# A change to a kernel

A Trainium2 kernel in Tile for eight cores. Each change is traced through the code before it is run; then its result is given, and at the end why.

## The inputs

From the reference program:

~~~python
D_MODEL = 1024
BATCH = 1
SEQ = 1024
DEPTH = 1
D_MIX = D_MODEL
RET_WIDTH = D_MIX // 2
RET_HEADS = 4
RET_HEAD_DIM = RET_WIDTH // RET_HEADS
RET_CHUNK = 128
ROPE_BASE = 10000.0
SSM_WIDTH = D_MIX - RET_WIDTH
SSM_GROUP = 16
SSM_GROUPS = SSM_WIDTH // SSM_GROUP
SSM_STATE = 64
DT_MIN = 1e-3
DT_MAX = 1e-1
D_FF = 4 * D_MODEL
NORM_EPS = 1e-6
IN_COLS = 4 * RET_WIDTH + SSM_WIDTH
kernel_name = "hymba_retnet_s5_sandwich_block"
_first_inputs = setup_float32
~~~

The reference program's inputs, by name, type and shape, before any split over the cores:

~~~text
x: bfloat16 [1, 1024, 1024]
norm_mix_pre: bfloat16 [1, 1024]
norm_mix_post: bfloat16 [1, 1024]
w_in: bfloat16 [1, 1024, 2560]
ret_gn_gain: bfloat16 [1, 512]
ssm_lambda_re: bfloat16 [1, 32, 64]
ssm_lambda_im: bfloat16 [1, 32, 64]
ssm_log_dt: bfloat16 [1, 32]
ssm_b_re: bfloat16 [1, 32, 64, 16]
ssm_b_im: bfloat16 [1, 32, 64, 16]
ssm_c_re: bfloat16 [1, 32, 16, 64]
ssm_c_im: bfloat16 [1, 32, 16, 64]
ssm_d: bfloat16 [1, 512]
w_glu: bfloat16 [1, 512, 1024]
w_out: bfloat16 [1, 1024, 1024]
norm_mlp_pre: bfloat16 [1, 1024]
norm_mlp_post: bfloat16 [1, 1024]
w_ff1: bfloat16 [1, 1024, 4096]
w_ff2: bfloat16 [1, 4096, 1024]
~~~

## The kernel

This version passes the check below. Parts that the changes do not touch are left out, as marked.

~~~python
import math
import ml_dtypes
import numpy as np
from concourse import bass, mybir
from concourse.masks import make_identity
from concourse.kernels.custom_comms.operand import DstId, remote_transfer
from concourse.libnrt import (
    TRN2_NUM_CORES_PER_NODE,
    PhysicalAddress,
    get_dma_mask_from_physical,
    logical_to_physical_core_id,
)
NODE = TRN2_NUM_CORES_PER_NODE
G8 = [list(range(8))]
BF = mybir.dt.bfloat16
F32 = mybir.dt.float32
ALU = mybir.AluOpType
ACTF = mybir.ActivationFunctionType
EPS = 1e-6
H = 4
NB = 64
NM = 9 + NB + 1
TWO_PI = 2.0 * math.pi
# ... lines 24 to 30 stand in the diff
        "ret_gn_gain": (None, QUAD),
        "ssm_lambda_re": (None, QUAD, None),
        "ssm_lambda_im": (None, QUAD, None),
        "ssm_log_dt": (None, QUAD),
        "ssm_b_re": (None, QUAD, None, None),
        "ssm_b_im": (None, QUAD, None, None),
        "ssm_c_re": (None, QUAD, None, None),
        "ssm_c_im": (None, QUAD, None, None),
        "ssm_d": (None, QUAD),
        "w_ff1": (None, None, QUAD),
        "w_ff2": (None, QUAD, None),
    }
def _core_constants():
    lg = np.log(1.0 - np.exp(np.linspace(math.log(1.0 / 32), math.log(1.0 / 512), H)))
    i = np.arange(128, dtype=np.float64)
    half = 64
    inv = 10000.0 ** (-np.arange(half, dtype=np.float32) / half)
    pos = np.arange(1024, dtype=np.float32)[:, None] * inv[None, :].astype(np.float32)
    rope = np.stack([np.cos(pos), np.sin(pos)], axis=1)
    rope = rope.reshape(2, 4, 128, 2, 64).transpose(0, 2, 1, 3, 4)
# ... lines 51 to 59 left out
    return out, np.ascontiguousarray(rope).astype(ml_dtypes.bfloat16)
def _shared_constants():
    p = np.arange(128)
    mult = np.concatenate([np.arange(9), 8 * np.arange(NB + 1)])
# ... lines 64 to 75 left out
def _masks(me, targets, per):
    taken, out = 0, []
    for t in targets:
# ... lines 79 to 83 left out
        out.append(m)
    return out
def _send(tcc, me, targets, per, sem, srcs, dsts):
    masks = _masks(me, targets, per)
    tr = []
    for t, m, s, d in zip(targets, masks, srcs, dsts):
        pa = PhysicalAddress.from_phys(t)
        tr.append(remote_transfer(dst_ids=[DstId(rid=pa.rid, pnc=pa.pnc)], dma_engine_mask=m,
                                  remote_sem=sem.sem, src=s, dst=d))
    tcc.remote_dma_fused(tr)
def kernel(tc, ins, outs):
    nc = tc.nc
    V, S, P, T = nc.vector, nc.scalar, nc.gpsimd, nc.tensor
# ... lines 97 to 100 left out
    sharedc = nc.inline_tensor(_shared_constants(), name="sharedc")
    x1d = nc.dram_tensor("x1d", [4, 32, 1024], BF)
    e4d = nc.dram_tensor("e4d", [4, 32, 4], F32)
    with tc.sbuf_pool(name="main", bufs=1) as mp:
        pse = tc.psum_pool(name="ps", bufs=1)
        psp, nbank = pse.__enter__(), 4
        ep = tc.sbuf_pool(name="early", bufs=1)
        sb = ep.__enter__()
        def st(shape, dt, name):
            return sb.tile(shape, dt, name=name)
        def mt_(shape, dt, name):
            return mp.tile(shape, dt, name=name)
        def ps(shape, dt, name):
            return psp.tile(shape, dt, name=name, tag="bank", bufs=nbank)
        def bank4(name):
            return psp.tile([128, 4, 512], F32, name=name, tag="quad", bufs=1)
        def dep(dma, gate):
            tc.add_manual_dep(dma.ins, gate.ins.name, mybir.DependencyInfo(mybir.DependencyClass.Sync, mybir.DependencyReason.DATA))
        man = tc.manual_schedule(engines={mybir.EngineType.PE, mybir.EngineType.Activation, mybir.EngineType.DVE, mybir.EngineType.Pool,
                                          mybir.EngineType.SP})
        man.__enter__()
        zero1 = st([128, 1], F32, "zero1")
        V.memset(zero1[:], 0.0)
        warm = mt_([128, 512], BF, "warm")
        V.memset(warm[:], 1.0)
        ones = mt_([128, 128], BF, "ones")
        V.memset(ones[:], 1.0)
        parr = st([4, 2, 2, 64], BF, "parr")
        ld = st([4, 2], BF, "ld")
        nc.sync.dma_start(out=ld[:], in_=ins["ssm_log_dt"][0].rearrange("(a b) -> a b", b=2))
# ... lines 131 to 137 stand in the diff
        ident = mt_([128, 128], BF, "ident")
        V.tensor_copy(out=ident[:], in_=identf)
        dum = st([128, 2], F32, "dum")
        S.activation(out=dum[:, 0:1], in_=zero1[:], func=ACTF.Exp)
        xT = st([128, 8, 512], BF, "xT")
        for h2 in range(2):
            nc.sync.dma_start_transpose(out=xT[:, 4 * h2:4 * h2 + 4], in_=ins["x"][0, :, 512 * h2:512 * h2 + 512])
        pida = nc.scalar.partition_id()
        jqa = pida % 4
        wsrc = ins["w_in"][0].rearrange("(kt p) (b h c) -> p kt b h c", p=128, b=5, h=4)
# ... lines 148 to 157 stand in the diff
        bri = st([128, 2, 4, 16], BF, "bri")
        P.dma_start(out=bri[:, 0], in_=ins["ssm_b_re"][0].rearrange("(a b) p c -> (b p) a c", b=2))
        P.dma_start(out=bri[:, 1], in_=ins["ssm_b_im"][0].rearrange("(a b) p c -> (b p) a c", b=2))
        cn = st([128, 2, 2, 64], BF, "cn")
        P.dma_start(out=cn[:, 0, 0], in_=ins["ssm_c_re"][0].rearrange("g c p -> (g c) p"))
        P.dma_start(out=cn[:, 1, 0], in_=ins["ssm_c_im"][0].rearrange("g c p -> (g c) p"))
        dsk = st([128, 1], BF, "dsk")
        P.dma_start(out=dsk[:], in_=ins["ssm_d"][0].rearrange("(c o) -> c o", o=1))
        pid = nc.sync.partition_id()
        jq = pid % 4
        cct = mt_([128, 134], F32, "cct")
        nc.sync.dma_start(out=cct[:], in_=corec[bass.ds(pid, 1), :, :].rearrange("r p f -> (r p) f"))
        rope = st([128, 4, 2, 64], BF, "rope")
        nc.sync.dma_start(out=rope[:], in_=ropec[bass.ds(pid // 4, 1)].rearrange("q p n t c -> (q p) n t c"))
        wqg = st([128, 2, 8, 128], BF, "wqg")
        nc.sync.dma_start(out=wqg[:, 0], in_=wslice(0, jq))
        nc.sync.dma_start(out=wqg[:, 1], in_=wslice(3, jq))
        gng = st([128, 128], BF, "gng")
        nc.sync.dma_start(out=gng[:], in_=ins["ret_gn_gain"][0].partition_broadcast(128))
        wg = mt_([128, 4, 1024], BF, "wg")
        wo = mt_([128, 8, 1024], BF, "wo")
        w1 = mt_([128, 8, 1024], BF, "w1")
        def rows(t, name, q):
            return nc.sync.dma_start(out=t[:, 2 * q:2 * q + 2], in_=ins[name][0, 256 * q:256 * q + 256].rearrange("(k p) c -> p k c", p=128))
        rows(wg, "w_glu", 0)
        rows(wg, "w_glu", 1)
        xo = mt_([128, 1024], BF, "xo")
        nc.sync.dma_start(out=xo[:], in_=ins["x"][0, bass.ds(jq * 128, 128), :])
        gpost = mt_([128, 1024], BF, "gpost")
        nc.sync.dma_start(out=gpost[:], in_=ins["norm_mix_post"][0].partition_broadcast(128))
        gpl = mt_([128, 256], BF, "gpl")
        gsrc = ins["norm_mlp_post"][0].rearrange("(b f) -> b f", b=4).unsqueeze(0).to_broadcast([32, 4, 256])
        nc.sync.dma_start(out=gpl[:], in_=gsrc)
        rows(wo, "w_out", 0)
        def warmup(n):
# ... lines 193 to 199 stand in the diff
        V.memset(Cx[:], 0.0)
        nhalf = mt_([128, 4], F32, "nhalf")
        P.memset(nhalf[:], -0.5)
        inb = mt_([128, 128], F32, "inb")
        P.memset(inb[:], 0.0)
        ins0 = mt_([128, 8], F32, "ins0")
        P.memset(ins0[:], 0.0)
        W = st([128, 2, 4, NB + 1], F32, "W")
        P.memset(W[:, :, :, 0], 0.0)
        mt = shct[:, 0:NM]
        mean4 = shct[:, NM:NM + 128]
        msg = st([128, 128], F32, "msg")
        msgs = st([128, 8], F32, "msgs")
        ym = mt_([128, 2, 4, 128], BF, "ym")
        hA = [mt_([128, 4, k1 - k0, 128], BF, "hA%d" % k0) for k0, k1 in HP]
        pr = mt_([128, 4, 1024], BF, "pr")
        fin = mt_([128, 4, 8, 256], BF, "fin")
        dt = st([4, 2], F32, "dt")
        S.activation(out=dt[:], in_=ld[:], func=ACTF.Exp)
        pr4 = st([4, 4, 2, 64], F32, "pr4")
        V.tensor_scalar(out=pr4[:, 2], in0=parr[:, 0], scalar1=-1e-4, scalar2=None, op0=ALU.min)
        V.tensor_copy(out=pr4[:, 3], in_=parr[:, 1])
        V.tensor_tensor(out=pr4[:, 0:2], in0=pr4[:, 2:4], in1=dt[:].unsqueeze(1).unsqueeze(3).to_broadcast([4, 2, 2, 64]), op=ALU.mult)
        pp_ps = ps([128, 16], F32, "pp_ps")
        for q in range(4):
            T.transpose(out=pp_ps[:, 4 * q:4 * q + 4], in_=pr4[:, q].rearrange("a b p -> a (b p)"), identity=identf[0:4, 0:4])
        gT_ps = ps([128, 2, 8], BF, "gT_ps")
        for q in range(2):
            T.transpose(out=gT_ps[:, q], in_=gr[:, q], identity=ident[0:8, 0:8])
        pp = st([128, 16], F32, "pp")
        V.tensor_copy(out=pp[:], in_=pp_ps[:])
        pa, pb, plr, pli = (pp[:, 4 * q:4 * q + 4] for q in range(4))
        ea = st([128, 4, 9], F32, "ea")
# ... lines 233 to 238 stand in the diff
        for kh in range(2):
            for n in range(4):
# ... lines 241 to 246 stand in the diff
        P.tensor_tensor(out=f[:, 0], in0=f[:, 0], in1=f[:, 1], op=ALU.add)
        D0 = st([128, 2, 4, NB + 1], F32, "D0")
        P.memset(D0[:], 0.0)
        Kb = st([128, 8, 128], BF, "Kb")
        P.memset(Kb[:], 0.0)
        xg = st([128, 8, 512], BF, "xg")
        def gain(k):
            if k % 2:
                S.activation(out=xg[:, k], in_=xT[:, k], func=ACTF.Copy, scale=gT[:, 0, k:k + 1])
            else:
                V.tensor_scalar(out=xg[:, k], in0=xT[:, k], scalar1=gT[:, 0, k:k + 1], scalar2=None, op0=ALU.mult)
        def angle_ops(t, k, act=False):
            c2 = TWO_PI - 6.28125
            turns = [
                lambda: S.activation(out=k, in_=t, func=ACTF.Copy, scale=1.0 / TWO_PI, bias=MAGIC),
                lambda: S.activation(out=k, in_=k, func=ACTF.Copy, bias=-MAGIC),
            ] if act else [
                lambda: V.tensor_scalar(out=k, in0=t, scalar1=1.0 / TWO_PI, scalar2=MAGIC, op0=ALU.mult, op1=ALU.add),
                lambda: V.tensor_scalar(out=k, in0=k, scalar1=MAGIC, scalar2=None, op0=ALU.subtract),
            ]
            return turns + [
                lambda: V.scalar_tensor_tensor(out=t, in0=k, scalar=-6.28125, in1=t, op0=ALU.mult, op1=ALU.add),
                lambda: V.scalar_tensor_tensor(out=t, in0=k, scalar=-c2, in1=t, op0=ALU.mult, op1=ALU.add),
            ]
        def table_ops(m0, m1, name):
# ... lines 272 to 276 left out
            ops = [lambda: V.tensor_tensor(out=th[:], in0=pb.unsqueeze(2).to_broadcast([128, 4, n]),
                                           in1=mt[:, m0:m1].unsqueeze(1).to_broadcast([128, 4, n]), op=ALU.mult)]
            ops += angle_ops(th[:], thk[:], act=(name == "b"))
            ops += [lambda: V.tensor_scalar(out=th[:], in0=th[:], scalar1=3.1415925, scalar2=-3.1415925, op0=ALU.min, op1=ALU.max)]
            def sines():
                S.activation(out=cs[:], in_=th[:], func=ACTF.Sin, scale=0.5)
                S.activation(out=sn[:], in_=th[:], func=ACTF.Sin)
            def cos0():
                if name == "b":
                    S.activation(out=cs[:], in_=cs[:], func=ACTF.Square)
                else:
                    V.tensor_tensor(out=cs[:], in0=cs[:], in1=cs[:], op=ALU.mult)
            def cos1():
                V.tensor_scalar(out=cs[:], in0=cs[:], scalar1=-2.0, scalar2=1.0, op0=ALU.mult, op1=ALU.add)
# ... lines 291 to 301 left out
        V.reciprocal(out=f[:, 1], in_=f[:, 0])
# ... lines 303 to 318 left out
        V.tensor_tensor(out=lp[:, 1], in0=ea[:], in1=sn9[:], op=ALU.mult)
# ... lines 320 to 322 left out
        V.tensor_tensor(out=lp[:, 0], in0=ea[:], in1=cs9[:], op=ALU.mult)
        dk = st([128, 2, 4, 8], F32, "dk")
        V.tensor_tensor(out=dk[:], in0=lp[:, 0:2, :, 1:9], in1=lp[:, 0:2, :, 0:8], op=ALU.subtract)
        P.tensor_tensor(out=f[:, 2], in0=plr, in1=f[:, 1], op=ALU.mult)
        P.tensor_tensor(out=f[:, 3], in0=pli, in1=f[:, 1], op=ALU.mult)
        ib = st([128, 4, 4, 16], F32, "ib")
        irb = f[:, 2].unsqueeze(2).to_broadcast([128, 4, 16])
        iib = f[:, 3].unsqueeze(2).to_broadcast([128, 4, 16])
        P.tensor_tensor(out=ib[:, 0], in0=bri[:, 0], in1=irb, op=ALU.mult)
        P.tensor_tensor(out=ib[:, 2], in0=bri[:, 1], in1=iib, op=ALU.mult)
        P.tensor_tensor(out=ib[:, 1], in0=bri[:, 1], in1=irb, op=ALU.mult)
        P.tensor_tensor(out=ib[:, 3], in0=bri[:, 0], in1=iib, op=ALU.mult)
        P.tensor_tensor(out=ib[:, 0], in0=ib[:, 0], in1=ib[:, 2], op=ALU.add)
        P.tensor_tensor(out=ib[:, 1], in0=ib[:, 1], in1=ib[:, 3], op=ALU.subtract)
        for ri in range(2):
            P.tensor_copy(out=cn[:, ri, 1], in_=cn[:, ri, 0])
        P.tensor_copy(out=D0[:, :, :, 1:NB + 1], in_=ea[:, :, 8:9].unsqueeze(1).to_broadcast([128, 2, 4, NB]))
        def kb(t, n, k0=0):
            return t[:, :, k0:k0 + n].rearrange("p g k -> p k g").unsqueeze(3).to_broadcast([128, n, 4, 16])
        def cb(t, n):
            return t.unsqueeze(1).to_broadcast([128, n, 4, 16])
        bt = st([128, 4, 8, 4, 16], F32, "bt")
        P.tensor_tensor(out=bt[:, 0], in0=kb(dk[:, 0], 8), in1=cb(ib[:, 0], 8), op=ALU.mult)
        ssn = st([128, 4], F32, "ssn")
# ... lines 347 to 357 stand in the diff
        cosb0()
        rq = st([128, 4], F32, "rq")
        rz = st([128, 4], F32, "rz")
# ... lines 361 to 375 stand in the diff
                S.copy(out=cst[hs[h2], ri], in_=ct_ps[hs[h2], ri].rearrange("p (g b c) -> p g b c", g=4, b=2)[:, :, h2, :])
        for h2 in range(2):
            for ri in range(2):
                S.activation(out=Cx[hs[h2], ri, 0, :, 16 * h2:16 * h2 + 16], in_=cst[hs[h2], ri], func=ACTF.Copy, scale=1.0 - 2 * ri)
        for n in range(4):
            S.activation(out=un[:, n], in_=pu[:, n], func=ACTF.Copy, scale=rn[:, n:n + 1])
        pk = ps([128, 4, 128], F32, "pk")
        pvv = ps([128, 4, 128], F32, "pvv")
        def proj(dst, w, ns):
            for n in ns:
                for k in range(8):
                    T.matmul(dst[:, n], lhsT=xg[:, k, 128 * n:128 * n + 128], rhs=w[:, k], start=(k == 0), stop=(k == 7))
        proj(pk, wkv[:, 0], (0, 1, 2))
        uT_ps = ps([128, 4, 128], BF, "uT_ps")
        for n in range(4):
            T.transpose(out=uT_ps[:, n], in_=un[:, n], identity=ident[:])
        uT = st([128, 512], BF, "uT")
        S.copy(out=uT[:], in_=uT_ps[:].rearrange("p a b -> p (a b)"))
        proj(pk, wkv[:, 0], (3,))
        Bv = Bx[:].rearrange("p r k (g b c) -> p r k g b c", g=4, b=2)
        for h2 in range(2):
            V.tensor_tensor(out=Bv[hs[h2], 0, :, :, h2, :], in0=bt[hs[h2], 0], in1=bt[hs[h2], 1], op=ALU.subtract)
        V.tensor_tensor(out=bt[:, 3], in0=kb(dk[:, 1], 8), in1=cb(ib[:, 0], 8), op=ALU.mult)
        for h2 in range(2):
            (P if h2 else V).tensor_tensor(out=Bv[hs[h2], 1, :, :, h2, :], in0=bt[hs[h2], 2], in1=bt[hs[h2], 3], op=ALU.add)
# ... lines 401 to 403 left out
        u3 = uT[:].rearrange("p (n t) -> p n t", t=8)
        def bt_part(ri):
            bp = ps([128, 8, 128], BF, "bp")
            for k in range(8):
                T.transpose(out=bp[:, k], in_=Bx[:, ri, k], identity=ident[:])
            S.copy(out=BT[:, ri, 4:8], in_=bp[:, 4:8])
            V.tensor_copy(out=BT[:, ri, 0:4], in_=bp[:, 0:4])
        def pv_part(ri):
            for t in range(8):
                for g in range(4):
                    sl = slice(32 * g, 32 * g + 32)
                    T.matmul(pvq[:, g, NB * ri:NB * ri + NB], lhsT=BT[sl, ri, 7 - t], rhs=u3[sl, :, t], start=(t == 0), stop=(t == 7),
                             tile_position=(32 * g, 0))
        xkv = st([128, 4, 2, 64], BF, "xkv")
        vn = st([128, 4, 128], BF, "vn")
        vz = st([128, 4, 128], BF, "vz")
        kr = st([128, 4, 2, 64], BF, "kr")
        ta = st([128, 4, 2, 64], BF, "ta")
        tb_ = st([128, 4, 2, 64], BF, "tb_")
        def rotate(src, dst):
            V.tensor_tensor(out=ta[:], in0=src[:], in1=rope[:, :, 0:1].to_broadcast([128, 4, 2, 64]), op=ALU.mult)
# ... lines 425 to 445 stand in the diff
        P.tensor_tensor(out=ctm[:, 1], in0=kb(lp[:, 1], 8, 1), in1=cb(cst[:, 1], 8), op=ALU.mult)
        P.tensor_tensor(out=ctm[:, 2], in0=kb(lp[:, 2], 8, 1), in1=cb(cst[:, 0], 8), op=ALU.mult)
        P.tensor_tensor(out=ctm[:, 3], in0=kb(lp[:, 0], 8, 1), in1=cb(cst[:, 1], 8), op=ALU.mult)
        def cx_part(ri, h2):
            P.tensor_tensor(out=Cx[hs[h2], ri, 1:9, :, 16 * h2:16 * h2 + 16], in0=ctm[hs[h2], 2 * ri], in1=ctm[hs[h2], 2 * ri + 1], op=ALU.subtract)
        ccx = tc.collective(replica_groups=G8, sems=17,
                            shared_outs=[inb[:], ins0[:], ym[:], *[t[:] for t in hA], pr[:], fin[:], x1d[:, :, :], e4d[:, :, :]])
        cc = ccx.__enter__()
        s_mss, s_msr, s_yr, s_ys, s_x1, *s_rest = cc.sems
        s_h, s_part, s_fin = s_rest[:3], s_rest[3:8], s_rest[8:]
        m1 = sb.tile([128, 2, 4, NB], F32, name="m1", tag="A1")
        m2 = sb.tile([128, 2, 4, NB], F32, name="m2", tag="A2")
        for r in range(2):
            V.tensor_tensor(out=m1[:, r], in0=csb[:, :, 1:1 + NB], in1=pv[:, r], op=ALU.mult)
            V.tensor_tensor(out=m2[:, r], in0=snb[:, :, 1:1 + NB], in1=pv[:, r], op=ALU.mult)
        V.tensor_tensor(out=W[:, 0, :, 1:], in0=m1[:, 0], in1=m2[:, 1], op=ALU.add)
        V.tensor_tensor(out=W[:, 1, :, 1:], in0=m1[:, 1], in1=m2[:, 0], op=ALU.subtract)
        Z = st([128, 2, 4, NB + 1], F32, "Z")
        def scan():
            V.tensor_tensor_scan(out=Z[:].rearrange("p a b c -> p (a b c)"), data0=D0[:].rearrange("p a b c -> p (a b c)"),
                                 data1=W[:].rearrange("p a b c -> p (a b c)"), initial=0.0, op0=ALU.mult, op1=ALU.add)
        scan()
        fz = st([128, 2, 2, 4], F32, "fz")
        cl = csb[:, :, NB].unsqueeze(1).to_broadcast([128, 2, 4])
        sl_ = snb[:, :, NB].unsqueeze(1).to_broadcast([128, 2, 4])
# ... lines 471 to 486 stand in the diff
                for ri in range(2):
                    T.matmul(kp[:, l], lhsT=Bx[:, ri, 4 * half + l], rhs=Cx[:, ri, 0].rearrange("p g c -> p (g c)"), start=(ri == 0), stop=(ri == 1))
# ... lines 489 to 499 stand in the diff
        gate = V.scalar_tensor_tensor(out=msg[:], in0=Rl[:, 2], scalar=g1, in1=sS[:, 3], op0=ALU.mult, op1=ALU.add)
        for arm, rank, phys in _arms(tc):
            if rank < 4:
                _send(cc, phys[rank], [phys[rank + 4]], 8, s_msr, [msg[:]], [inb[:]])
            else:
                cc.wait_inc(s_msr, 8, acquire=[inb[:]])
        for q in range(1, 4):
# ... lines 507 to 515 stand in the diff
        d2 = sb.tile([128, 2, 4, NB], F32, name="d2", tag="A2")
        sbt = st([128, 2, 4, NB], BF, "sbt")
        V.tensor_tensor(out=d1[:], in0=cd, in1=Z[:, :, :, 0:NB], op=ALU.mult)
        V.tensor_tensor(out=d2[:], in0=sd, in1=Z[:, :, :, 0:NB], op=ALU.mult)
# ... lines 520 to 558 stand in the diff
                dep(d, gate)
        for arm, rank, phys in _arms(tc):
# ... lines 561 to 587 stand in the diff
        for n in range(4):
# ... lines 589 to 604 stand in the diff
                dep(d, gate)
        for arm, rank, phys in _arms(tc):
            q, j = rank // 4, rank % 4
            _send(cc, phys[rank], phys[4 * q:4 * q + 4], 4, s_yr, [yrT[:, t] for t in range(4)], [ym[:, 0, j]] * 4)
        cc.wait_inc(s_yr, 16, acquire=[ym[:, 0]])
        pa_ = ps([128, 4, 128], F32, "pa_")
        for b in range(4):
            for i in range(4):
                T.matmul(pa_[:, b], lhsT=wg[:, i, 128 * b:128 * b + 128], rhs=ym[:, 1, i], start=(i == 0), stop=(i == 3))
        yg = mt_([128, 4, 128], BF, "yg")
        V.scalar_tensor_tensor(out=yg[:], in0=tb[:], scalar=1.0, in1=pa_[:], op0=ALU.add, op1=ALU.mult)
        ep.__exit__(None, None, None)
        pse.__exit__(None, None, None)
        psl = tc.psum_pool(name="psl", bufs=1, reuse_waits="tile")
        psp, nbank = psl.__enter__(), 8
        lpool = tc.sbuf_pool(name="late", bufs=1, reuse_waits="tile")
        sb = lpool.__enter__()
        w2 = st([128, 8, 1024], BF, "w2")
# ... lines 623 to 641 stand in the diff
        S.activation(out=mb[:, 1], in_=mx[1][:], func=ACTF.Copy, scale=rm[:])
        V.scalar_tensor_tensor(out=mb[:, 0], in0=mx[0][:], scalar=rm[:], in1=gpost[:, 0:512], op0=ALU.mult, op1=ALU.mult)
        V.tensor_tensor(out=x1[:, 0:512], in0=mb[:, 0], in1=xo[:, 0:512], op=ALU.add)
        V.tensor_tensor(out=mb[:, 1], in0=mb[:, 1], in1=gpost[:, 512:1024], op=ALU.mult)
        for pc, (k0, k1) in enumerate(HP):
            hT_ps = ps([128, 4, 128], BF, "hT_ps")
            for k in range(k0, k1):
                T.transpose(out=hT_ps[:, k - k0], in_=x1[:, 128 * k:128 * k + 128], identity=ident[:])
            for k in range(k0, k1):
                g = gT[:, 1, k:k + 1]
                if k % 2:
                    S.activation(out=hT[:, k], in_=hT_ps[:, k - k0], func=ACTF.Copy, scale=g)
                else:
                    V.tensor_scalar(out=hT[:, k], in0=hT_ps[:, k - k0], scalar1=g, scalar2=None, op0=ALU.mult)
            if pc == 0:
                V.tensor_tensor(out=x1[:, 512:1024], in0=mb[:, 1], in1=xo[:, 512:1024], op=ALU.add)
            for arm, rank, phys in _arms(tc):
# ... lines 659 to 661 left out
        warmup(8)
        for hh in range(2):
            S.activation(out=junk[:, hh], in_=x1[:, 512 * hh:512 * hh + 512], func=ACTF.Square, accum_out=ss[:, 2 + hh:3 + hh])
        e4 = st([128, 4], F32, "e4")
        V.tensor_tensor(out=e4[:, 0:1], in0=ss[:, 2:3], in1=ss[:, 3:4], op=ALU.add)
        V.tensor_scalar(out=e4[:, 0:1], in0=e4[:, 0:1], scalar1=1.0 / 1024, scalar2=EPS, op0=ALU.mult, op1=ALU.add)
        V.tensor_scalar(out=e4[:, 1:2], in0=e4[:, 0:1], scalar1=e4[:, 0:1], scalar2=EPS, op0=ALU.mult, op1=ALU.mult)
        e4b = st([128, 4], F32, "e4b")
        V.tensor_copy(out=e4b[:], in_=e4[:, 1:2].to_broadcast([128, 4]))
# ... lines 671 to 675 left out
        cc.wait_inc(s_x1, 32, acquire=[x1d[:, :, :], e4d[:, :, :]])
        gate = V.tensor_copy(out=e4b[0:1, 0:1], in_=hA[2][0:1, 0, 0, 0:1])
        for q in range(4):
            d = rows(w2, "w_ff2", q)
            if q == 0:
                dep(d, gate)
        x1l = st([128, 4, 256], BF, "x1l")
        e4l = st([128, 4], F32, "e4l")
        nc.sync.dma_start(out=x1l[:], in_=x1d[:, :, :].rearrange("t k (b f) -> (k b) t f", b=4))
        nc.sync.dma_start(out=e4l[:], in_=e4d[:, :, :].rearrange("t k b -> (k b) t"))
        Sel = st([128, 4, 32, 4], BF, "Sel")
        P.memset(Sel[:], 0.0)
        for b in range(4):
            P.tensor_copy(out=Sel[:, b, :, b], in_=shct[:, NM + 128:NM + 160])
        aT = st([128, 8, 512], BF, "aT")
        pf = [ps([128, 512], F32, "pf")[:] for _ in range(8)]
        for pc, (k0, k1) in enumerate(HP):
            for ft in range(8):
                for k in range(k0, k1):
                    T.matmul(pf[ft], lhsT=w1[:, k, 128 * ft:128 * ft + 128], rhs=hA[pc][:, :, k - k0], start=(k == 0), stop=(k == 7))
                if k1 == 8:
                    rl = sb.tile([128, 512], F32, name="rl", tag="rl", bufs=3)
                    S.activation(out=rl[:], in_=pf[ft], func=ACTF.Relu)
# ... lines 699 to 704 stand in the diff
                T.matmul(pm[:], lhsT=aT[:, ft, 128 * t:128 * t + 128], rhs=w2[:, ft, 512 * hh:512 * hh + 512],
# ... lines 706 to 712 stand in the diff
        def exchange(t, c0, c1, sem):
            for arm, rank, phys in _arms(tc):
                q, j = rank // 4, rank % 4
                _send(cc, phys[rank], phys[4 * q:4 * q + 4], 4, sem, [part[32 * r:32 * r + 32, t, c0:c1] for r in range(4)],
                      [pr[32 * j:32 * j + 32, t, c0:c1]] * 4)
            cc.wait_inc(sem, 16, acquire=[pr[:, t, c0:c1]])
        fst = {}
        def total(t, sm, b0, b1):
            for b in range(b0, b1):
                T.matmul(sm[:], lhsT=Sel[:, b].rearrange("p k b -> p (k b)"), rhs=pr[:, t, 256 * b:256 * b + 256],
                         start=(b == 0), stop=(b == 3))
        def weigh(t, sm):
            s2 = sb.tile([128, 2], F32, name="s2", tag="s2", bufs=2)
            om = sb.tile([128, 256], F32, name="om", tag="om", bufs=2)
            S.activation(out=junk[:, 0, 0:256], in_=sm[:], func=ACTF.Square, accum_out=s2[:, 0:1])
            V.tensor_tensor(out=om[:], in0=sm[:], in1=gpl[:], op=ALU.mult)
            fst[t] = (s2, om)
        def scale(t):
            s2, om = fst[t]
            ms = ps([128, 1], F32, "ms")
            T.matmul(ms[:], lhsT=mean4, rhs=s2[:, 0:1], start=True, stop=True)
            V.tensor_tensor(out=s2[:, 1:2], in0=ms[:], in1=e4l[:, t:t + 1], op=ALU.add)
            P.tensor_tensor(out=s2[:, 1:2], in0=s2[:, 1:2], in1=nhalf[:, 0:1], op=ALU.pow)
            V.scalar_tensor_tensor(out=fo[:, t], in0=om[:], scalar=s2[:, 1:2], in1=x1l[:, t], op0=ALU.mult, op1=ALU.add)
        def deliver(t):
            for arm, rank, phys in _arms(tc):
                _send(cc, phys[rank], [phys[0]], 8, s_fin[t], [fo[:, t]], [fin[:, t, rank]])
        def middle(t):
            def at(ft):
                if ft == 1:
                    sm = ps([128, 256], F32, "sm")
                    total(t, sm, 0, 4)
                    weigh(t, sm)
                if ft == 6:
                    scale(t)
# ... lines 748 to 753 left out
                deliver(t - 1)
        ffn2(3, 0)
        exchange(3, 0, 512, s_part[3])
        ffn2(3, 1, middle(2))
        exchange(3, 512, 1024, s_part[4])
        deliver(2)
        sm = ps([128, 256], F32, "sm")
        total(3, sm, 0, 4)
        weigh(3, sm)
        scale(3)
        deliver(3)
        for arm, rank, phys in _arms(tc):
            if rank == 0:
                for t in range(4):
                    cc.wait_inc(s_fin[t], 64, acquire=[fin[:, t]])
        od = out[0].rearrange("(q t j k) (b f) -> t q (k b) j f", q=2, t=4, j=4, b=4)
        pids = nc.sync.partition_id()
# ... lines 771 to 777 stand in the diff
        lpool.__exit__(None, None, None)
~~~

## The check

Each version is built for the chip and then run in the instruction-level simulator with its race detector on. The run must end, and the outputs must be finite and agree with the reference within bounds. A version can fail by a data race, a semaphore race, a deadlock, NaN or inf, wrong values, a read of memory that it has not written, or a refusal by the build. The simulator fills memory that was never written with NaN and refuses most reads of bytes that still belong to an earlier tile. Tile gives a tile its slot at its first write; tiles of one tag take their slots in the order in which the code first writes them, while other ready work may be reordered; a deadlock over slots is found when the kernel is built.

## Change 1, to the kernel above

~~~diff
--- before.py
+++ after.py
@@ -24,7 +24,7 @@
 MAGIC = 12582912.0
 QUAD = ("core_b", "hbm")
 HP = ((0, 2), (2, 4), (4, 8))
-GLUF = 4.0
+GLUF = 2.0
 def input_shard_spec():
     return {
         "x": (None, "core_a", None),
@@ -131,7 +131,7 @@
         nc.sync.dma_start(out=parr[:, 0], in_=ins["ssm_lambda_re"][0].rearrange("(a b) p -> a b p", b=2))
         nc.sync.dma_start(out=parr[:, 1], in_=ins["ssm_lambda_im"][0].rearrange("(a b) p -> a b p", b=2))
         shct = mt_([128, 234], F32, "shct")
-        nc.sync.dma_start(out=shct[:], in_=sharedc[:, :])
+        S.dma_start(out=shct[:], in_=sharedc[:, :])
         identf = mt_([128, 128], F32, "identf")
         make_identity(nc, identf[:])
         identf = identf[:]
@@ -148,10 +148,7 @@
         def wslice(b, jq):
             return wsrc[:, :, b, bass.ds(jq, 1), :].rearrange("p k h c -> p k (h c)")
         wu = st([128, 8, 128], BF, "wu")
-        S.dma_start(out=wu[:], in_=wslice(4, jqa))
         wkv = st([128, 2, 8, 128], BF, "wkv")
-        S.dma_start(out=wkv[:, 0], in_=wslice(1, jqa))
-        S.dma_start(out=wkv[:, 1], in_=wslice(2, jqa))
         gr = st([8, 2, 128], BF, "gr")
         P.dma_start(out=gr[:, 0], in_=ins["norm_mix_pre"][0].rearrange("(k p) -> k p", p=128))
         P.dma_start(out=gr[:, 1], in_=ins["norm_mlp_pre"][0].rearrange("(k p) -> k p", p=128))
@@ -193,7 +190,7 @@
             wps = ps([128, 512], F32, "wps")
             for _ in range(n):
                 T.matmul(wps[:], lhsT=ones[:], rhs=warm[:], start=True, stop=True)
-        warmup(9)
+        warmup(6)
         Bx = st([128, 2, 8, 128], BF, "Bx")
         Cx = st([128, 2, 9, 4, 32], BF, "Cx")
         V.memset(Bx[:], 0.0)
@@ -233,6 +230,9 @@
         V.tensor_tensor(out=ea[:], in0=pa.unsqueeze(2).to_broadcast([128, 4, 9]), in1=mt[:, 0:9].unsqueeze(1).to_broadcast([128, 4, 9]), op=ALU.mult)
         S.activation(out=ea[:], in_=ea[:], func=ACTF.Exp)
         S.activation(out=dum[:, 1:2], in_=ea[:, 0, 0:1], func=ACTF.Silu)
+        S.dma_start(out=wu[:], in_=wslice(4, jqa))
+        S.dma_start(out=wkv[:, 0], in_=wslice(1, jqa))
+        S.dma_start(out=wkv[:, 1], in_=wslice(2, jqa))
         gT = mt_([128, 2, 8], F32, "gT")
         V.tensor_copy(out=gT[:], in_=gT_ps[:])
         gram = bank4("gram")
@@ -241,6 +241,7 @@
                 for k in range(4 * kh, 4 * kh + 4):
                     xn = xT[:, k, 128 * n:128 * n + 128]
                     T.matmul(gram[:, n, 0:128], lhsT=xn, rhs=xn, start=(k == 0), stop=(k == 7))
+            warmup(3)
         f = st([128, 4, 4], F32, "f")
         P.tensor_tensor(out=f[:, 0], in0=plr, in1=plr, op=ALU.mult)
         P.tensor_tensor(out=f[:, 1], in0=pli, in1=pli, op=ALU.mult)
@@ -347,11 +348,10 @@
         gj = st([128, 128], BF, "gj")
         rn = st([128, 4], F32, "rn")
         for n in range(4):
-            V.tensor_tensor_reduce(out=gj[:], in0=gram[:, n, 0:128], in1=identf, scale=1.0, scalar=0.0, op0=ALU.mult, op1=ALU.add,
+            V.tensor_tensor_reduce(out=gj[:], in0=gram[:, n, 0:128], in1=identf, scale=1.0 / 1024, scalar=EPS, op0=ALU.mult, op1=ALU.add,
                                    accum_out=ssn[:, n:n + 1])
             if n % 2:
-                V.tensor_scalar(out=rn[:, n - 1:n + 1], in0=ssn[:, n - 1:n + 1], scalar1=1.0 / 1024, scalar2=EPS, op0=ALU.mult, op1=ALU.add)
-                P.tensor_tensor(out=rn[:, n - 1:n + 1], in0=rn[:, n - 1:n + 1], in1=nhalf[:, 0:2], op=ALU.pow)
+                P.tensor_tensor(out=rn[:, n - 1:n + 1], in0=ssn[:, n - 1:n + 1], in1=nhalf[:, 0:2], op=ALU.pow)
         V.tensor_tensor(out=bt[:, 1], in0=kb(dk[:, 1], 8), in1=cb(ib[:, 1], 8), op=ALU.mult)
         opsb[5]()
         sinesb()
@@ -361,15 +361,17 @@
         P.tensor_tensor(out=bt[:, 2], in0=kb(dk[:, 0], 8), in1=cb(ib[:, 1], 8), op=ALU.mult)
         P.tensor_tensor(out=rz[:], in0=rn[:], in1=rn[:], op=ALU.mult)
         P.tensor_tensor(out=rq[:], in0=rn[:], in1=cct[:, 129:130].to_broadcast([128, 4]), op=ALU.mult)
+        rq2 = st([128, 4], F32, "rq2")
+        P.tensor_tensor(out=rq2[:], in0=rq[:], in1=rq[:], op=ALU.mult)
+        ct_ps = ps([128, 2, 128], BF, "ct_ps")
+        for ri in range(2):
+            T.transpose(out=ct_ps[:, ri], in_=cn[:, ri].rearrange("p d s -> p (d s)"), identity=ident[:])
         pu = ps([128, 4, 128], F32, "pu")
         un = st([128, 4, 128], BF, "un")
         for n in range(4):
             for k in range(8):
                 T.matmul(pu[:, n], lhsT=xg[:, k, 128 * n:128 * n + 128], rhs=wu[:, k], start=(k == 0), stop=(k == 7))
         hs = [slice(64 * h2, 64 * h2 + 64) for h2 in range(2)]
-        ct_ps = ps([128, 2, 128], BF, "ct_ps")
-        for ri in range(2):
-            T.transpose(out=ct_ps[:, ri], in_=cn[:, ri].rearrange("p d s -> p (d s)"), identity=ident[:])
         cst = st([128, 2, 4, 16], F32, "cst")
         for h2 in range(2):
             for ri in range(2):
@@ -425,21 +427,34 @@
             V.tensor_tensor(out=tb_[:], in0=src[:], in1=rope[:, :, 1:2].to_broadcast([128, 4, 2, 64]), op=ALU.mult)
             V.tensor_tensor(out=dst[:, :, 0], in0=ta[:, :, 0], in1=tb_[:, :, 1], op=ALU.subtract)
             V.tensor_tensor(out=dst[:, :, 1], in0=ta[:, :, 1], in1=tb_[:, :, 0], op=ALU.add)
+        def flip(src, dst):
+            fl = ps([128, 4, 128], BF, "fl")
+            for n in range(4):
+                T.transpose(out=fl[:, n], in_=src[:, n].rearrange("p a c -> p (a c)"), identity=ident[:])
+            S.copy(out=dst[:], in_=fl[:])
+        xq = st([128, 4, 2, 64], BF, "xq")
+        qr = st([128, 4, 2, 64], BF, "qr")
+        sg = st([128, 4, 128], BF, "sg")
+        qT = st([128, 4, 128], BF, "qT")
+        kT = st([128, 4, 128], BF, "kT")
         bt_part(0)
         S.copy(out=xkv[:].rearrange("p n a c -> p n (a c)"), in_=pk[:])
         proj(pvv, wkv[:, 1], (0, 1))
         pv_part(0)
-        rotate(xkv, kr)
+        V.tensor_tensor(out=ta[:], in0=xkv[:], in1=rope[:, :, 0:1].to_broadcast([128, 4, 2, 64]), op=ALU.mult)
+        V.tensor_tensor(out=tb_[:], in0=xkv[:], in1=rope[:, :, 1:2].to_broadcast([128, 4, 2, 64]), op=ALU.mult)
         bt_part(1)
+        V.tensor_tensor(out=kr[:, :, 0], in0=ta[:, :, 0], in1=tb_[:, :, 1], op=ALU.subtract)
+        V.tensor_tensor(out=kr[:, :, 1], in0=ta[:, :, 1], in1=tb_[:, :, 0], op=ALU.add)
         proj(pvv, wkv[:, 1], (2, 3))
         pv_part(1)
         for n in range(4):
             S.activation(out=vn[:, n], in_=pvv[:, n], func=ACTF.Copy, scale=rz[:, n:n + 1])
-        V.tensor_scalar(out=vz[:], in0=vn[:], scalar1=cct[:, 128:129], scalar2=None, op0=ALU.mult)
         pv = pvq[:, :, 0:2 * NB].rearrange("p g (r n) -> p r g n", r=2)
-        sS = ps([128, 4, 128], F32, "sS")
-        for n in range(4):
-            T.matmul(sS[:, n], lhsT=kr[:, n].rearrange("p a c -> p (a c)"), rhs=vz[:, n], start=True, stop=True)
+        pq = ps([128, 4, 128], F32, "pq")
+        proj(pq, wqg[:, 0], (0, 1, 2, 3))
+        S.copy(out=xq[:].rearrange("p n a c -> p n (a c)"), in_=pq[:])
+        flip(kr, kT)
         ctm = st([128, 4, 8, 4, 16], F32, "ctm")
         P.tensor_scalar(out=lp[:, 2], in0=lp[:, 1], scalar1=-1.0, scalar2=None, op0=ALU.mult)
         P.tensor_tensor(out=ctm[:, 0], in0=kb(lp[:, 0], 8, 1), in1=cb(cst[:, 0], 8), op=ALU.mult)
@@ -471,16 +486,17 @@
         V.tensor_tensor(out=fz[:, 0], in0=Z[:, :, :, NB], in1=cl, op=ALU.mult)
         V.tensor_tensor(out=fz[:, 1], in0=Z[:, :, :, NB], in1=sl_, op=ALU.mult)
         V.tensor_tensor(out=msgs[:, 0:4], in0=fz[:, 0, 0], in1=fz[:, 1, 1], op=ALU.subtract)
-        gate = V.tensor_tensor(out=msgs[:, 4:8], in0=fz[:, 0, 1], in1=fz[:, 1, 0], op=ALU.add)
-        cx_part(0, 0)
+        V.tensor_tensor(out=msgs[:, 4:8], in0=fz[:, 0, 1], in1=fz[:, 1, 0], op=ALU.add)
+        for ri in range(2):
+            for h2 in range(2):
+                cx_part(ri, h2)
         for arm, rank, phys in _arms(tc):
             if rank < 4:
                 _send(cc, phys[rank], [phys[rank + 4]], 8, s_mss, [msgs[:]], [ins0[:]])
             else:
                 cc.wait_inc(s_mss, 8, acquire=[ins0[:]])
-        cx_part(0, 1)
-        cx_part(1, 0)
-        cx_part(1, 1)
+        V.tensor_scalar(out=vz[:], in0=vn[:], scalar1=cct[:, 128:129], scalar2=None, op0=ALU.mult)
+        rotate(xq, qr)
         for half in range(2):
             kp = ps([128, 4, 128], F32, "kp")
             for l in range(4):
@@ -489,11 +505,19 @@
             for g in range(4):
                 sl = slice(32 * g, 32 * g + 32)
                 S.copy(out=Kb[sl, 4 * half:4 * half + 4, 32 * g:32 * g + 32], in_=kp[sl, :, 32 * g:32 * g + 32])
-        xq = st([128, 4, 2, 64], BF, "xq")
-        qr = st([128, 4, 2, 64], BF, "qr")
-        sg = st([128, 4, 128], BF, "sg")
+        pg = ps([128, 4, 128], F32, "pg")
+        proj(pg, wqg[:, 1], (0, 1, 2, 3))
+        sS = ps([128, 4, 128], F32, "sS")
+        for n in range(4):
+            T.matmul(sS[:, n], lhsT=kr[:, n].rearrange("p a c -> p (a c)"), rhs=vz[:, n], start=True, stop=True)
+        for n in range(4):
+            S.activation(out=sg[:, n], in_=pg[:, n], func=ACTF.Silu, scale=rn[:, n:n + 1])
+        S.activation(out=dum[:, 0:1], in_=sg[:, 3, 0:1], func=ACTF.Gelu_apprx_tanh)
+        flip(qr, qT)
         g1 = cct[:, 131:132]
         Rl = st([128, 3, 128], F32, "Rl")
+        Rb = st([128, 3, 128], BF, "Rb")
+        Ri = st([128, 4, 128], BF, "Ri")
         V.tensor_copy(out=Rl[:, 0], in_=sS[:, 0])
         V.scalar_tensor_tensor(out=Rl[:, 1], in0=Rl[:, 0], scalar=g1, in1=sS[:, 1], op0=ALU.mult, op1=ALU.add)
         V.scalar_tensor_tensor(out=Rl[:, 2], in0=Rl[:, 1], scalar=g1, in1=sS[:, 2], op0=ALU.mult, op1=ALU.add)
@@ -507,9 +531,18 @@
             d = rows(wo, "w_out", q)
             if q == 1:
                 dep(d, gate)
+        S.copy(out=Rb[:], in_=Rl[:])
         V.scalar_tensor_tensor(out=Kb[:, 0], in0=ident[:], scalar=dsk[:], in1=Kb[:, 0], op0=ALU.mult, op1=ALU.add)
+        pY = ps([128, NB, 8], F32, "pY")
+        for l in range(8):
+            T.matmul(pY[:, :, l:8], lhsT=Kb[:, l], rhs=u3[:, :, 0:8 - l], start=(l == 0), stop=False)
+        sT_ps = ps([128, 4, 128], F32, "sT_ps")
+        for n in range(4):
+            T.matmul(sT_ps[:, n], lhsT=kT[:, n], rhs=qT[:, n], start=True, stop=True)
         V.tensor_copy(out=W[:, :, :, 0], in_=ins0[:].rearrange("p (a b) -> p a b", a=2))
         scan()
+        sT = st([128, 4, 128], BF, "sT")
+        V.tensor_tensor(out=sT[:], in0=sT_ps[:], in1=cct[:, 0:128].unsqueeze(1).to_broadcast([128, 4, 128]), op=ALU.mult)
         cd = csb[:, :, 0:NB].unsqueeze(1).to_broadcast([128, 2, 4, NB])
         sd = snb[:, :, 0:NB].unsqueeze(1).to_broadcast([128, 2, 4, NB])
         d1 = sb.tile([128, 2, 4, NB], F32, name="d1", tag="A1")
@@ -520,39 +553,20 @@
         V.tensor_tensor(out=sbt[:, 0], in0=d1[:, 0], in1=d2[:, 1], op=ALU.subtract)
         V.tensor_tensor(out=sbt[:, 1], in0=d1[:, 1], in1=d2[:, 0], op=ALU.add)
         for n in range(4):
-            pqg = ps([128, 2, 128], F32, "pqg")
-            for k in range(8):
-                T.matmul(pqg[:], lhsT=xg[:, k, 128 * n:128 * n + 128], rhs=wqg[:, :, k], start=(k == 0), stop=(k == 7))
-            S.activation(out=xq[:, n].rearrange("p a c -> p (a c)"), in_=pqg[:, 0], func=ACTF.Copy, scale=rq[:, n:n + 1])
-            S.activation(out=sg[:, n], in_=pqg[:, 1], func=ACTF.Silu, scale=rn[:, n:n + 1])
-        qT = st([128, 4, 128], BF, "qT")
-        kT = st([128, 4, 128], BF, "kT")
-        def flip(src, dst):
-            fl = ps([128, 4, 128], BF, "fl")
-            for n in range(4):
-                T.transpose(out=fl[:, n], in_=src[:, n].rearrange("p a c -> p (a c)"), identity=ident[:])
-            S.copy(out=dst[:], in_=fl[:])
-        flip(kr, kT)
-        pY = ps([128, NB, 8], F32, "pY")
-        for l in range(8):
-            T.matmul(pY[:, :, l:8], lhsT=Kb[:, l], rhs=u3[:, :, 0:8 - l], start=(l == 0), stop=False)
-        rotate(xq, qr)
+            S.activation(out=Ri[:, n], in_=inb[:], func=ACTF.Copy, scale=cct[:, 130 + n:131 + n])
+        yp = ps([128, 4, 128], F32, "yp")
+        for n in range(4):
+            T.matmul(yp[:, n], lhsT=sT[:, n], rhs=vn[:, n], start=True, stop=False)
+            if n:
+                T.matmul(yp[:, n], lhsT=qT[:, n], rhs=Rb[:, n - 1], start=False, stop=False)
+            T.matmul(yp[:, n], lhsT=qT[:, n], rhs=Ri[:, n], start=False, stop=True)
         for t in range(8):
             for ri in range(2):
                 for g in range(4):
                     T.matmul(pY[32 * g:32 * g + 32, :, t], lhsT=Cx[:, ri, t + 1, g], rhs=sbt[:, ri, g], start=False,
                              stop=(t == 7 and ri == 1), tile_position=(0, 32 * g))
-        pYf = pY[:].rearrange("p n t -> p (n t)")
         ysT = st([128, 4, 128], BF, "ysT")
-        y2 = sb.tile([128, 512], F32, name="y2", tag="A1")
-        S.activation(out=y2[:], in_=pYf, func=ACTF.Square)
-        V.scalar_tensor_tensor(out=y2[:], in0=y2[:], scalar=1.0 / 0.044715, in1=pYf, op0=ALU.add, op1=ALU.mult)
-        flip(qr, qT)
-        S.activation(out=y2[:], in_=y2[:], func=ACTF.Tanh, scale=0.044715 * math.sqrt(2.0 / math.pi))
-        V.tensor_tensor(out=sg[:], in0=sg[:], in1=gng[:].unsqueeze(1).to_broadcast([128, 4, 128]), op=ALU.mult)
-        Rp = st([128, 4, 128], BF, "Rp")
-        V.scalar_tensor_tensor(out=Rp[:, 1], in0=inb[:], scalar=cct[:, 131:132], in1=Rl[:, 0], op0=ALU.mult, op1=ALU.add)
-        gate = V.scalar_tensor_tensor(out=ysT[:].rearrange("p a b -> p (a b)"), in0=y2[:], scalar=1.0, in1=pYf, op0=ALU.add, op1=ALU.mult)
+        gate = S.activation(out=ysT[:].rearrange("p a b -> p (a b)"), in_=pY[:].rearrange("p n t -> p (n t)"), func=ACTF.Gelu_apprx_tanh)
         for q in range(2):
             d = rows(w1, "w_ff1", q)
             if q == 0:
@@ -561,27 +575,17 @@
             q, j = rank // 4, rank % 4
             _send(cc, phys[rank], phys[4 * q:4 * q + 4], 4, s_ys, [ysT[:, t] for t in range(4)], [ym[:, 1, j]] * 4)
         cc.wait_inc(s_ys, 16, acquire=[ym[:, 1]])
-        sT_ps = ps([128, 4, 128], F32, "sT_ps")
-        for n in range(4):
-            T.matmul(sT_ps[:, n], lhsT=kT[:, n], rhs=qT[:, n], start=True, stop=True)
-        sT = st([128, 4, 128], BF, "sT")
-        V.tensor_tensor(out=sT[:], in0=sT_ps[:], in1=cct[:, 0:128].unsqueeze(1).to_broadcast([128, 4, 128]), op=ALU.mult)
-        S.copy(out=Rp[:, 0], in_=inb[:])
-        for n in range(2, 4):
-            V.scalar_tensor_tensor(out=Rp[:, n], in0=inb[:], scalar=cct[:, 130 + n:131 + n], in1=Rl[:, n - 1], op0=ALU.mult, op1=ALU.add)
-        yp = ps([128, 4, 128], F32, "yp")
+        V.tensor_tensor(out=sg[:], in0=sg[:], in1=gng[:].unsqueeze(1).to_broadcast([128, 4, 128]), op=ALU.mult)
         bst = st([128, 4, 6], F32, "bst")
         mv = st([128, 4, 2], F32, "mv")
         for n in range(4):
-            T.matmul(yp[:, n], lhsT=sT[:, n], rhs=vn[:, n], start=True, stop=False)
-            T.matmul(yp[:, n], lhsT=qT[:, n], rhs=Rp[:, n], start=False, stop=True)
-        for n in range(4):
             V.bn_stats(out=bst[:, n], in_=yp[:, n])
         for n in range(4):
             V.bn_aggr(out=mv[:, n], in_=bst[:, n])
         gs_ = st([128, 4], F32, "gs_")
-        V.tensor_scalar(out=gs_[:], in0=mv[:, :, 1], scalar1=1.0 / GLUF ** 2, scalar2=EPS / GLUF ** 2, op0=ALU.mult, op1=ALU.add)
-        P.tensor_tensor(out=gs_[:], in0=gs_[:], in1=nhalf[:], op=ALU.pow)
+        V.tensor_tensor(out=gs_[:], in0=mv[:, :, 1], in1=rq2[:], op=ALU.mult)
+        P.tensor_scalar(out=gs_[:], in0=gs_[:], scalar1=EPS, scalar2=-0.5, op0=ALU.add, op1=ALU.pow)
+        P.tensor_tensor(out=gs_[:], in0=gs_[:], in1=rq[:], op=ALU.mult)
         yn = st([128, 4, 128], F32, "yn")
         yr = st([128, 4, 128], BF, "yr")
         yrT_ps = ps([128, 4, 128], BF, "yrT_ps")
@@ -589,16 +593,16 @@
             V.scalar_tensor_tensor(out=yn[:, n], in0=yp[:, n], scalar=mv[:, n, 0:1], in1=sg[:, n], op0=ALU.subtract, op1=ALU.mult)
             S.activation(out=yr[:, n], in_=yn[:, n], func=ACTF.Copy, scale=gs_[:, n:n + 1])
         yrT = st([128, 4, 128], BF, "yrT")
-        warmup(6)
+        warmup(4)
         pb_ = ps([128, 4, 128], F32, "pb_")
         for b in range(4):
             for i in range(4):
                 T.matmul(pb_[:, b], lhsT=wg[:, i, 512 + 128 * b:640 + 128 * b], rhs=ym[:, 1, i], start=(i == 0), stop=(i == 3))
         tb = st([128, 4, 128], F32, "tb")
-        S.activation(out=tb[:], in_=pb_[:], func=ACTF.Tanh, scale=0.25)
+        S.activation(out=tb[:], in_=pb_[:], func=ACTF.Tanh, scale=0.5)
         for n in range(4):
             T.transpose(out=yrT_ps[:, n], in_=yr[:, n], identity=ident[:])
-        gate = S.copy(out=yrT[:], in_=yrT_ps[:])
+        gate = S.activation(out=yrT[:], in_=yrT_ps[:], func=ACTF.Copy, scale=GLUF)
         for q in range(2, 4):
             d = rows(w1, "w_ff1", q)
             if q == 2:
@@ -623,19 +627,18 @@
         mx = [ps([128, 512], F32, "mx") for _ in range(2)]
         for hh in range(2):
             for i in range(4):
-                T.matmul(mx[hh][:], lhsT=ym[:, 0, i], rhs=wo[:, i, 512 * hh:512 * hh + 512], start=(i == 0), stop=False)
+                T.matmul(mx[hh][:], lhsT=yg[:, i], rhs=wo[:, 4 + i, 512 * hh:512 * hh + 512], start=(i == 0), stop=False)
         for hh in range(2):
             for i in range(4):
-                T.matmul(mx[hh][:], lhsT=yg[:, i], rhs=wo[:, 4 + i, 512 * hh:512 * hh + 512], start=False, stop=(i == 3))
+                T.matmul(mx[hh][:], lhsT=ym[:, 0, i], rhs=wo[:, i, 512 * hh:512 * hh + 512], start=False, stop=(i == 3))
         warmup(8)
         junk = st([128, 2, 512], BF, "junk")
         ss = st([128, 4], F32, "ss")
         rm = st([128, 1], F32, "rm")
-        S.activation(out=junk[:, 0], in_=mx[0][:], func=ACTF.Square, accum_out=ss[:, 0:1])
-        V.tensor_scalar(out=rm[:], in0=ss[:, 0:1], scalar1=1.0 / 1024, scalar2=EPS * GLUF ** 2, op0=ALU.mult, op1=ALU.add)
-        S.activation(out=junk[:, 1], in_=mx[1][:], func=ACTF.Square, accum_out=ss[:, 1:2])
-        V.scalar_tensor_tensor(out=rm[:], in0=ss[:, 1:2], scalar=1.0 / 1024, in1=rm[:], op0=ALU.mult, op1=ALU.add)
-        P.tensor_tensor(out=rm[:], in0=rm[:], in1=nhalf[:, 0:1], op=ALU.pow)
+        S.activation(out=junk[:, 0], in_=mx[0][:], func=ACTF.Square, scale=1.0 / 32, accum_out=ss[:, 0:1])
+        V.tensor_scalar(out=ss[:, 0:1], in0=ss[:, 0:1], scalar1=EPS * GLUF ** 2, scalar2=None, op0=ALU.add)
+        S.activation(out=junk[:, 1], in_=mx[1][:], func=ACTF.Square, scale=1.0 / 32, accum_out=ss[:, 1:2])
+        P.tensor_scalar(out=rm[:], in0=ss[:, 1:2], scalar1=ss[:, 0:1], scalar2=-0.5, op0=ALU.add, op1=ALU.pow)
         x1 = st([128, 1024], BF, "x1")
         mb = st([128, 2, 512], BF, "mb")
         hT = st([128, 8, 128], BF, "hT")
@@ -699,6 +702,7 @@
                     V.tensor_tensor(out=aT[:, ft], in0=rl[:], in1=pf[ft], op=ALU.mult)
         part = st([128, 4, 1024], BF, "part")
         fo = st([128, 4, 256], BF, "fo")
+        last = []
         def ffn2(t, hh, mid=None):
             pm = ps([128, 512], F32, "pm")
             for ft in range(8):
@@ -706,7 +710,10 @@
                          start=(ft == 0), stop=(ft == 7))
                 if mid:
                     mid(ft)
-            if hh:
+            if hh and t == 3:
+                V.tensor_copy(out=part[:, t, 512:768], in_=pm[:, 0:256])
+                last.append(S.copy(out=part[:, t, 768:1024], in_=pm[:, 256:512]))
+            elif hh:
                 S.copy(out=part[:, t, 512:1024], in_=pm[:])
             else:
                 V.tensor_copy(out=part[:, t, 0:512], in_=pm[:])
@@ -771,7 +778,9 @@
         with tc.If(pids == 0):
             for t in range(4):
                 for q in range(2):
-                    nc.sync.dma_start(out=od[t, q], in_=fin[:, t, 4 * q:4 * q + 4])
+                    d = nc.sync.dma_start(out=od[t, q], in_=fin[:, t, 4 * q:4 * q + 4])
+                    if (t, q) == (1, 0):
+                        dep(d, last[0])
         man.__exit__(None, None, None)
         ccx.__exit__(None, None, None)
         psl.__exit__(None, None, None)
~~~

### Trace

1. The diff in order.
- GLUF goes 4.0 to 2.0.
- The `shct` load moves to the ScalarE queue; the three `wu`/`wkv` loads move down on that queue, after the Silu dummy.
- Warmups: 9 becomes 6, `warmup(3)` is added inside the `kh` loop, 6 becomes 4 near `pb_`.
- `ssn` now comes out already scaled with EPS; the `tensor_scalar` into `rn` goes.
- New `rq2`; `ct_ps` moves ahead of `pu`.
- `flip`, `xq`, `qr`, `sg`, `qT`, `kT` are declared earlier; `rotate(xkv, kr)` is split around `bt_part(1)`; new tile `pq`; `vz` and `sS` move later.
- All four `cx_part` calls precede the `s_mss` send; `pqg` is replaced by `pq` and `pg`; new `Rb`, `Ri`; `Rp` and `y2` go.
- Gelu becomes one activation; `gs_`, `tb`, `yrT` are rescaled.
- `mx` accumulation order swaps; `rm` is recomputed.
- `ffn2(3,1)` splits its evacuation; one output DMA gains a dep on `last[0]`.

2. Can the four "bank" slots deadlock? The schedule is manual, so count tiles with accesses still to come at each first write. `wps` has no reader. `pp_ps` and `gT_ps` are read before the gram loop in program order, so both `warmup(3)` tiles find slots. `ct_ps`, then `pu`: two. `pk`, `uT_ps`: two. `bp` with `pk`: two. `pvv`, second `bp`: two. `pq` is read into `xq` before `fl`. Each `kp` is read before the next. `pg`, `sS`, `fl` of `qr`: three at most. `pY`, `sT_ps`, then `yp`: three at most. Then `wps`, `pb_`, `yrT_ps`: `yrT_ps` takes its slot only at its transposes, after `tb` has read `pb_`. Three never becomes five. The quad tag still holds `gram`; the definition of `pvq` is in left-out lines. No slot cycle appears.

3. Does warmup inside the open gram accumulation clear its bits? `gram[:, n, 0:128]` sits at n * 2 KiB, one bank per n, and `wps` is another tile. A `start` clears only its own bank, as the Trainium skill's PSUM page states. Groups n=0..3 with k=0..3 then k=4..7 are untouched.

4. Are `pY` and `yp` groups safe? `pY` opens with `start=(l == 0)` and stays open while `sT_ps` and `yp` run in other banks. Within `yp`, n=0 issues start then stop; n=1 issues start, `Rb[:, 0]`, `Ri[:, 1]` with stop; n=3 uses `Rb[:, 2]`. Each next `start` comes after the previous group has stopped, so only finished data lose their bits, and data are not erased.

5. Is the carried state still right? Before, `Rp[:, n]` was `inb*cct[130+n] + Rl[n-1]` for n=1..3 and plain `inb` for n=0. Now n=1..3 split that sum into two matmuls. For n=0 it is `inb*cct[:, 130]`. Columns 131, 132, 133 scale one, two and three chunks, so 130 should be the zeroth power, one. The lines that fill it are left out; the pattern supports one but does not print it.

6. Is the query scale right after `xq` loses `scale=rq`? `sT = kT.T @ qT` is [key, query]; `yp = sT.T @ vn` puts query on partitions. So each `yp[:, n]` lacks a factor `rq[:, n]` per partition. Variance becomes `mv*rq2`; `gs_ = (mv*rq2 + EPS)^-0.5 * rq`; mean and `yp` carry the same missing factor. The product matches the normalised value. `rq2`, `rq` are written on Pool well before.

7. Does GLUF balance? The old y2 path gave twice gelu, so `tanh(0.25*pb)` and factor 4. Now `ysT` is gelu once: `tanh(0.5*pb)+1` is twice the sigmoid, so `yg` carries 2. `yrT` is scaled by GLUF = 2. Both halves of `mx` carry 2, and `rm` adds `EPS*4`. Square with scale 1/32 gives x²/1024, so `rm` is the inverse root over both halves. Consistent.

8. Does `ssn` with scale 1/1024 and initial EPS equal the old value? The diagonal times identity, scaled, summed from EPS, is mean square plus EPS. Were EPS misplaced it would still be tiny. The pow then reads `ssn` directly; `ssn` is fp32 SBUF, legal for Pool.

9. New operands on Pool: `gs_` add, pow with immediates; `rm` with `scalar1=ss[:, 0:1]` and immediate -0.5. All are SBUF, so GpSimd's bar on PSUM is not touched. `e4` mixes a pointer and an immediate the same way on VectorE; for Pool the Trainium skill does not say. `nhalf` shows Pool evaluating pow.

10. The swapped `mx` order: first matmul is `yg` with `wo[:, 4+i]`, start at i=0; last is `ym[:, 0, i]` with `wo[:, i]`, stop at i=3. Each hh has its own tile. `ym[:, 0]` is acquired by `cc.wait_inc(s_yr, 16, ...)` earlier.

11. Can `ta`/`tb_` be overwritten early? VectorE writes them from `xkv`, copies BT, then forms both halves of `kr`; `rotate(xq, qr)` comes later on the same engine. Tile tracks the reuse. `kr` is flipped after both halves are formed.

12. Cross-core order: rank 0 sends `msgs` then `msg`; rank 4 waits 8 on `s_mss` then 8 on `s_msr`. Sends and waits remain in the same sequence, and the `cx_part` operations now precede rather than follow them. `Ri` reads `inb` after the acquire on receivers and after the memset on ranks 0 to 3. VectorE's scan waits for `ins0`, whose send depends on the first scan only. No loop.

13. `wu` and `wkv` are first read in `pu` and `proj(pk, ...)`, after their loads in program order; `jqa` is already set. `shct` is read by `ea` after its load. `dma_start_transpose` stays on SP alone, so there is one transposing stream.

14. The split evacuation: VectorE reads `pm[:, 0:256]` and ScalarE `pm[:, 256:512]`, one bank. Concurrent reads there would be a collision, but Tile serialises two engines on one bank, as `bp` in `bt_part` already needs. Both writes to `part` precede `exchange(3, 512, 1024, ...)`.

15. Is `last[0]` filled, and can the dep hang? `ffn2(3, 1, middle(2))` runs at build time and appends it. That ScalarE copy never waits on the SP output DMA, so the edge is acyclic.

16. Space and names: added are `rq2` 16 B, `Rb` 768 B, `Ri` 1024 B; `Rp` 1024 B goes. Growth is under 1 KiB. No printed line still names `Rp`, `y2` or `pqg`.

17. Weighing: no fault was followed to failure. The riskiest new access is the n=0 use of `cct[:, 130]`, supported by the 131 to 133 pattern only, with Pool's add-then-pow next; the riskiest new bank sharing is the `pm` split, closed by Tile's bank tracking. The forecast is a pass.

Verdict before the run: it passes the check (chance of passing: 83 in 100).

### Result

The version was refused by the build.

~~~text
AssertionError: tensor_scalar on nc.gpsimd: op0=add and op1=pow must each be one of bypass, add, subtract, mult, max, min, is_equal, is_gt, is_ge, is_le, is_lt, the Pool engine's TENSOR_SCALAR op set (neuron-cc: NCC_IXCG966 "Instruction engine check failed (Pool)"; a bit-vector op pair is a Vector-engine-only form there, NCC_IBIR766). not_equal and the bit-vector ops run on nc.vector.tensor_scalar; divide, pow, mod and abs_max on neither engine's tensor_scalar
~~~

## Trying a fix

The message refuses an `nc.gpsimd` tensor_scalar whose pair is `op0=add`, `op1=pow`: `add` is in the Pool engine's TENSOR_SCALAR set, `pow` is not, and neither engine's tensor_scalar takes it. It names no tile. The change writes that pair twice on `P`: for `gs_` with `scalar1=EPS, scalar2=-0.5`, which comes first in program order, and for `rm` with `scalar1=ss[:, 0:1], scalar2=-0.5`. Each folded a separate add and a `P.tensor_tensor` pow into one instruction. The values are sound, so a repair has to supply the same sum and then the power through an accepted form. `P.tensor_tensor` with `op=ALU.pow` and `nhalf`, filled with -0.5, is used in the passing kernel for both tiles. Moving the pair to `V` would meet the same refusal, so both lines are split on Pool.

~~~diff
--- before.py
+++ after.py
@@ -585,5 +585,6 @@
         gs_ = st([128, 4], F32, "gs_")
         V.tensor_tensor(out=gs_[:], in0=mv[:, :, 1], in1=rq2[:], op=ALU.mult)
-        P.tensor_scalar(out=gs_[:], in0=gs_[:], scalar1=EPS, scalar2=-0.5, op0=ALU.add, op1=ALU.pow)
+        P.tensor_scalar(out=gs_[:], in0=gs_[:], scalar1=EPS, scalar2=None, op0=ALU.add)
+        P.tensor_tensor(out=gs_[:], in0=gs_[:], in1=nhalf[:], op=ALU.pow)
         P.tensor_tensor(out=gs_[:], in0=gs_[:], in1=rq[:], op=ALU.mult)
         yn = st([128, 4, 128], F32, "yn")
@@ -639,5 +640,6 @@
         V.tensor_scalar(out=ss[:, 0:1], in0=ss[:, 0:1], scalar1=EPS * GLUF ** 2, scalar2=None, op0=ALU.add)
         S.activation(out=junk[:, 1], in_=mx[1][:], func=ACTF.Square, scale=1.0 / 32, accum_out=ss[:, 1:2])
-        P.tensor_scalar(out=rm[:], in0=ss[:, 1:2], scalar1=ss[:, 0:1], scalar2=-0.5, op0=ALU.add, op1=ALU.pow)
+        P.tensor_tensor(out=rm[:], in0=ss[:, 1:2], in1=ss[:, 0:1], op=ALU.add)
+        P.tensor_tensor(out=rm[:], in0=rm[:], in1=nhalf[:, 0:1], op=ALU.pow)
         x1 = st([128, 1024], BF, "x1")
         mb = st([128, 2, 512], BF, "mb")
~~~

No tensor_scalar in the printed lines holds `pow` any more. The add of `EPS` alone is in the allowed set, and the shapes [128, 4] and [128, 1] match `nhalf` and its first column. Each split adds one Pool instruction and no tile, and Tile orders the read after the write. The risk left is a second fault that the build refusal hid, such as the dependency on `last[0]` inside `tc.If` or the value of `cct[:, 130]`; a pass remains likely. Chance of passing: 82 in 100.

The patched version passed the check.

The run confirms that the build accepts both split forms and that the outputs agree; the two hunks ran only together, and the patched version was not run on a chip. The patch cures the fault and gives up only the fusing of add and power. "Each folded a separate add" is inexact: the earlier adds sat in VectorE mult-and-add instructions for `gs_` and `rm`. No further printed `tensor_scalar` needs mending.

## Why change 1 failed

The rule comes from the message: both ops of a Pool `tensor_scalar` have to be in that instruction's own op set, and a power is outside it. The `gs_` line likely raised first, as it is written first; the same rule covers `rm`. Before the change, the `gs_`, `rm` and `rn` powers were all Pool `tensor_tensor` instructions against `nhalf`, a form that this rule does not touch.

On a chip. The build refuses this version, so no program exists and nothing reaches a chip.

The trace in hindsight. Step 9 went wrong. It listed the right operands, but closed with "`nhalf` shows Pool evaluating pow". That shows pow in `tensor_tensor`, another instruction; legality in `tensor_scalar` was assumed. The `e4` line it cited uses mult and mult, on VectorE, so it supports only the mix of pointer and immediate.

The printed code held a sign: a -0.5 tile, `P.memset(nhalf[:], -0.5)`, kept for powers that an immediate could have expressed, and no `tensor_scalar` with pow in the earlier kernel's printed lines. A sign is not a proof; the op list itself appears only in the message.

Step 14's "Concurrent reads there would be a collision, but Tile serialises" holds, and the patched version keeps that split. Step 3 holds too. Step 12 overstates the `cx_part` move: before the change `cx_part(0, 0)` already preceded the `s_mss` send and all four preceded the `s_msr` one, so three calls moved, ahead of the `s_mss` send; this has no part in the refusal.

To carry over. When a change writes a `tensor_scalar` on Pool, newly or by fusing other instructions, check both ops against that instruction's own op set on that engine; pow working in `tensor_tensor` says nothing of `tensor_scalar`, which by the message takes pow on neither Pool nor VectorE.
